# Token transposes of the last value pair moved to other PSUM banks beside the attention pipeline, and the second modulation chunk built earlier on the vector engine

A Trainium2 kernel in raw Bass, reviewed for correctness before it was run.

## The reference

~~~python
import math
import jax, jax.numpy as jnp
from jax import lax
import numpy as np
D_MODEL = 2048
BATCH = 1
SEQ = 512
DEPTH = 1
DEC_BATCH = 8
DEC_SEQ = 8
PAST_LEN = 256
PAGE_SIZE = 128
D_ATT = D_MODEL // 2
HD_A = 64
H_A = D_ATT // (2 * HD_A)
H_M = 4
D_MV = D_MODEL // 2
DV_M = D_MV // H_M
DK_M = DV_M // 2
D_MQK = H_M * DK_M
CHUNK = 64
QBLK = 128
EPS = 1e-6
SPLITS = (D_ATT, D_ATT, D_ATT, D_ATT, D_MQK, D_MQK, D_MV, D_MV, D_MV, H_M, H_M, D_MODEL, D_MODEL)
D_IN = 4 * D_ATT + 2 * D_MQK + 3 * D_MV + 2 * H_M + 2 * D_MODEL
kernel_name = 'hybrid_diffattn_mlstm_step'
def rmsnorm(x, g):
    xf = x.astype(jnp.float32)
    xf = xf * lax.rsqrt(jnp.mean(xf * xf, axis=-1, keepdims=True) + EPS)
    return (xf * g.astype(jnp.float32)).astype(x.dtype)
def split_in(u):
    idx = [int(i) for i in np.cumsum(SPLITS)[:-1]]
    return jnp.split(u, idx, axis=-1)
def alibi_slopes():
    return 2.0 ** (-8.0 * jnp.arange(1, H_A + 1, dtype=jnp.float32) / H_A)
def diff_attention(q, k, v, q_pos, k_pos, lam):
    s = jnp.einsum('bqhcd,bkhcd->bhcqk', q.astype(jnp.float32), k.astype(jnp.float32)) * (HD_A ** -0.5)
    dist = (q_pos[:, None] - k_pos[None, :]).astype(jnp.float32)
    bias = -alibi_slopes()[:, None, None, None] * dist[None, None]
    s = jnp.where(k_pos[None, :] <= q_pos[:, None], s + bias, -jnp.inf)
    p = jax.nn.softmax(s, axis=-1)
    a = p[:, :, 0] - lam * p[:, :, 1]
    return jnp.einsum('bhqk,bkhe->bqhe', a.astype(v.dtype), v)
def mlstm_chunk(carry, xs):
    C, n, m = carry
    q, k, v, ig, lf = xs
    L = q.shape[2]
    b = jnp.cumsum(lf, axis=-1)
    a = b + m[..., None]
    causal = jnp.tril(jnp.ones((L, L), dtype=bool))
    dmat = jnp.where(causal, b[..., :, None] - b[..., None, :] + ig[..., None, :], -jnp.inf)
    m_t = jnp.maximum(a, jnp.max(dmat, axis=-1))
    s = jnp.einsum('bhtk,bhsk->bhts', q, k) * jnp.exp(dmat - m_t[..., None])
    inter = jnp.exp(a - m_t)
    num = inter[..., None] * jnp.einsum('bhtk,bhvk->bhtv', q, C) + jnp.einsum('bhts,bhsv->bhtv', s, v)
    den = inter * jnp.einsum('bhtk,bhk->bht', q, n) + jnp.sum(s, axis=-1)
    h = num / jnp.maximum(jnp.abs(den), jnp.exp(-m_t))[..., None]
    m_new = m_t[..., -1]
    wk = jnp.exp(b[..., -1:] - b + ig - m_new[..., None])
    decay = jnp.exp(a[..., -1] - m_new)
    C_new = decay[..., None, None] * C + jnp.einsum('bhs,bhsv,bhsk->bhvk', wk, v, k)
    n_new = decay[..., None] * n + jnp.einsum('bhs,bhsk->bhk', wk, k)
    return (C_new, n_new, m_new), h
def mlstm(q, k, v, ig, lf, C0, n0, m0):
    B, T = q.shape[:2]
    L = math.gcd(T, CHUNK)
    nc = T // L
    def to_chunks(x):
        x = jnp.moveaxis(x.astype(jnp.float32), 2, 1)
        x = x.reshape(x.shape[:2] + (nc, L) + x.shape[3:])
        return jnp.moveaxis(x, 2, 0)
    xs = (to_chunks(q), to_chunks(k), to_chunks(v), to_chunks(ig), to_chunks(lf))
    carry0 = (C0.astype(jnp.float32), n0.astype(jnp.float32), m0.astype(jnp.float32))
    (C1, n1, m1), h = lax.scan(mlstm_chunk, carry0, xs)
    h = jnp.moveaxis(h, 0, 2).reshape(B, H_M, T, DV_M)
    return jnp.transpose(h, (0, 2, 1, 3)).astype(q.dtype), C1, n1, m1
def attend_prompt(q, k_rows, v_rows, lam):
    B, T = q.shape[:2]
    nb = T // QBLK
    k = k_rows.reshape(B, T, H_A, 2, HD_A)
    pos = jnp.arange(T, dtype=jnp.int32)
    qb = jnp.moveaxis(q.reshape(B, nb, QBLK, H_A, 2, HD_A), 1, 0)
    pb = pos.reshape(nb, QBLK)
    out = lax.map(lambda args: diff_attention(args[0], k, v_rows, args[1], pos, lam), (qb, pb))
    return jnp.moveaxis(out, 0, 1).reshape(B, T, H_A, 2 * HD_A)
def attend_sample(q, k_rows, v_rows, lam, cache_k, cache_v, page_table):
    Bd, T = q.shape[:2]
    past_len = page_table.shape[1] * PAGE_SIZE
    k_past = cache_k[page_table].reshape(Bd, past_len, H_A, 2 * HD_A)
    v_past = cache_v[page_table].reshape(Bd, past_len, H_A, 2 * HD_A)
    k_all = jnp.concatenate([k_past.astype(k_rows.dtype), k_rows], axis=1).reshape(Bd, past_len + T, H_A, 2, HD_A)
    v_all = jnp.concatenate([v_past.astype(v_rows.dtype), v_rows], axis=1)
    q_pos = past_len + jnp.arange(T, dtype=jnp.int32)
    k_pos = jnp.arange(past_len + T, dtype=jnp.int32)
    return diff_attention(q, k_all, v_all, q_pos, k_pos, lam)
def sublayer(x, c, attend, C0, n0, m0, lam, lam_init, w_ada, b_ada, norm_pre, norm_post, w_in,
             b_igate, b_fgate, attn_head_norm, mlstm_head_norm, w_br_a, w_br_m, w_out):
    B, T, _ = x.shape
    mod = jax.nn.silu(c) @ w_ada + b_ada
    shift, scale, gate = jnp.split(mod[:, None, :], 3, axis=-1)
    h = rmsnorm(x, norm_pre) * (1 + scale) + shift
    u = h @ w_in
    q_a, k_a, v_a, z_a, q_m, k_m, v_m, o_m, z_m, i_m, f_m, g_a, g_m = split_in(u)
    q_a = q_a.reshape(B, T, H_A, 2, HD_A)
    k_rows = k_a.reshape(B, T, H_A, 2 * HD_A)
    v_rows = v_a.reshape(B, T, H_A, 2 * HD_A)
    att = attend(q_a, k_rows, v_rows, lam)
    att = rmsnorm(att, attn_head_norm.reshape(H_A, 2 * HD_A)) * (1 - lam_init)
    y_a = (att.reshape(B, T, D_ATT) * jax.nn.silu(z_a)) @ w_br_a
    qm = q_m.reshape(B, T, H_M, DK_M)
    km = k_m.reshape(B, T, H_M, DK_M) * (DK_M ** -0.5)
    vm = v_m.reshape(B, T, H_M, DV_M)
    ig = (i_m + b_igate).astype(jnp.float32)
    lf = jax.nn.log_sigmoid((f_m + b_fgate).astype(jnp.float32))
    hm, C1, n1, m1 = mlstm(qm, km, vm, ig, lf, C0, n0, m0)
    hm = rmsnorm(hm, mlstm_head_norm.reshape(H_M, DV_M)).reshape(B, T, D_MV)
    y_m = (jax.nn.sigmoid(o_m) * hm * jax.nn.silu(z_m)) @ w_br_m
    y = (jax.nn.sigmoid(g_a) * y_a + jax.nn.sigmoid(g_m) * y_m) @ w_out
    out = x + gate * rmsnorm(y, norm_post)
    return out, k_rows, v_rows, C1, n1, m1
def setup_inputs(seed: int = 0) -> dict:
    key = jax.random.key(seed)
    ks = jax.random.split(key, 28)
    n_pages = PAST_LEN // PAGE_SIZE
    n_used = DEC_BATCH * n_pages
    n_pool = n_used + max(1, n_used // 4)
    page_table = jax.random.permutation(ks[0], n_pool)[:n_used].astype(jnp.int32).reshape(DEC_BATCH, n_pages)
    nrm = jax.random.normal
    f32 = jnp.float32
    return {
        'x_prompt': nrm(ks[1], (BATCH, SEQ, D_MODEL), f32),
        'x_sample': nrm(ks[2], (DEC_BATCH, DEC_SEQ, D_MODEL), f32),
        'cache_k': nrm(ks[3], (DEPTH, n_pool, PAGE_SIZE, H_A, 2 * HD_A), f32),
        'cache_v': nrm(ks[4], (DEPTH, n_pool, PAGE_SIZE, H_A, 2 * HD_A), f32),
        'state_C': 0.1 * nrm(ks[5], (DEPTH, DEC_BATCH, H_M, DV_M, DK_M), f32),
        'state_n': 0.5 * nrm(ks[6], (DEPTH, DEC_BATCH, H_M, DK_M), f32),
        'state_m': nrm(ks[7], (DEPTH, DEC_BATCH, H_M), f32),
        'page_table': page_table,
        'c_prompt': nrm(ks[8], (BATCH, D_MODEL), f32),
        'c_sample': nrm(ks[9], (DEC_BATCH, D_MODEL), f32),
        'w_ada': 0.5 * D_MODEL ** -0.5 * nrm(ks[10], (DEPTH, D_MODEL, 3 * D_MODEL), f32),
        'b_ada': 0.02 * nrm(ks[11], (DEPTH, 3 * D_MODEL), f32),
        'norm_pre': 1.0 + 0.05 * nrm(ks[12], (DEPTH, D_MODEL), f32),
        'norm_post': 1.0 + 0.05 * nrm(ks[13], (DEPTH, D_MODEL), f32),
        'w_in': D_MODEL ** -0.5 * nrm(ks[14], (DEPTH, D_MODEL, D_IN), f32),
        'b_igate': 0.1 * nrm(ks[15], (DEPTH, H_M), f32),
        'b_fgate': jnp.linspace(3.0, 6.0, H_M, dtype=f32) + 0.1 * nrm(ks[16], (DEPTH, H_M), f32),
        'lambda_q1': 0.1 * nrm(ks[17], (DEPTH, HD_A), f32),
        'lambda_k1': 0.1 * nrm(ks[18], (DEPTH, HD_A), f32),
        'lambda_q2': 0.1 * nrm(ks[19], (DEPTH, HD_A), f32),
        'lambda_k2': 0.1 * nrm(ks[20], (DEPTH, HD_A), f32),
        'attn_head_norm': 1.0 + 0.05 * nrm(ks[21], (DEPTH, D_ATT), f32),
        'mlstm_head_norm': 1.0 + 0.05 * nrm(ks[22], (DEPTH, D_MV), f32),
        'w_br_a': D_ATT ** -0.5 * nrm(ks[23], (DEPTH, D_ATT, D_MODEL), f32),
        'w_br_m': D_MV ** -0.5 * nrm(ks[24], (DEPTH, D_MV, D_MODEL), f32),
        'w_out': D_MODEL ** -0.5 * nrm(ks[25], (DEPTH, D_MODEL, D_MODEL), f32),
    }
def reference(x_prompt, x_sample, cache_k, cache_v, state_C, state_n, state_m, page_table, c_prompt, c_sample,
              w_ada, b_ada, norm_pre, norm_post, w_in, b_igate, b_fgate, lambda_q1, lambda_k1, lambda_q2,
              lambda_k2, attn_head_norm, mlstm_head_norm, w_br_a, w_br_m, w_out):
    xp, xs = x_prompt, x_sample
    kp_l, vp_l, Cp_l, np_l, mp_l = [], [], [], [], []
    ks_l, vs_l, Cs_l, ns_l, ms_l = [], [], [], [], []
    for layer in range(DEPTH):
        lam_init = 0.8 - 0.6 * math.exp(-0.3 * layer)
        lam = (jnp.exp(jnp.dot(lambda_q1[layer], lambda_k1[layer]).astype(jnp.float32))
               - jnp.exp(jnp.dot(lambda_q2[layer], lambda_k2[layer]).astype(jnp.float32)) + lam_init)
        weights = (w_ada[layer], b_ada[layer], norm_pre[layer], norm_post[layer], w_in[layer], b_igate[layer],
                   b_fgate[layer], attn_head_norm[layer], mlstm_head_norm[layer], w_br_a[layer], w_br_m[layer],
                   w_out[layer])
        B = xp.shape[0]
        C0 = jnp.zeros((B, H_M, DV_M, DK_M), jnp.float32)
        n0 = jnp.zeros((B, H_M, DK_M), jnp.float32)
        m0 = jnp.zeros((B, H_M), jnp.float32)
        xp, kp, vp, Cp, n_p, mp = sublayer(xp, c_prompt, attend_prompt, C0, n0, m0, lam, lam_init, *weights)
        ck, cv = cache_k[layer], cache_v[layer]
        att_s = lambda q, k, v, lm: attend_sample(q, k, v, lm, ck, cv, page_table)
        xs, k_s, v_s, Cs, n_s, ms = sublayer(xs, c_sample, att_s, state_C[layer], state_n[layer], state_m[layer],
                                             lam, lam_init, *weights)
        kp_l.append(kp); vp_l.append(vp); Cp_l.append(Cp); np_l.append(n_p); mp_l.append(mp)
        ks_l.append(k_s); vs_l.append(v_s); Cs_l.append(Cs); ns_l.append(n_s); ms_l.append(ms)
    return (xp, xs,
            jnp.stack(kp_l), jnp.stack(vp_l), jnp.stack(Cp_l), jnp.stack(np_l), jnp.stack(mp_l),
            jnp.stack(ks_l), jnp.stack(vs_l), jnp.stack(Cs_l), jnp.stack(ns_l), jnp.stack(ms_l))
_drawn_inputs = setup_inputs
def setup_inputs(seed=0):
    import zlib
    import numpy as np
    out = dict(_drawn_inputs(seed))
    spreads = {}
    factors = {'norm_post': 3.851,
     'b_igate': 8.0,
     'lambda_q1': 4.645,
     'lambda_k1': 8.0,
     'lambda_q2': 8.0,
     'lambda_k2': 8.0,
     'attn_head_norm': 4.725,
     'mlstm_head_norm': 6.974}
    for name, (base, spread) in spreads.items():
        noise = np.random.default_rng([zlib.crc32(name.encode()), seed]).standard_normal(out[name].shape)
        drawn = base * np.exp(spread * noise) if base else spread * noise
        out[name] = __import__('jax').numpy.asarray(drawn.astype(out[name].dtype))
    for name, factor in factors.items():
        out[name] = (out[name] * factor).astype(out[name].dtype)
    return out
~~~

## The kernel before

This version passed the check below.

Parts that the change does not touch are left out, as marked.

~~~python
import math
from contextlib import ExitStack
import concourse.bass as bass
from concourse import mybir
F32 = mybir.dt.float32
F32R = mybir.dt.float32r
I32 = mybir.dt.int32
ALU = mybir.AluOpType
ACT = mybir.ActivationFunctionType
AX = mybir.AxisListType
P = 128
D = 2048
KT = D // P
TP = 512
NB = 8
TS = 8
NS = NB * TS
T = TP + NS
HALF = T // 2
GSPLIT = 256
KG = KT // 2
V0 = 4 * KG - 4
QN = 4 * KG
NT = TP // P
HA = 8
DH = 64
HM = 4
DV = 256
DATT = HA * P
DMV = HM * DV
DMQK = HM * P
PAGES = 2
EPS = 1e-6
LAM_INIT = 0.8 - 0.6 * math.exp(-0.3 * 0)
NEG = -1e30
LOW = -3e38
SLOPE = [2.0 ** (-8.0 * (h + 1) / HA) for h in range(HA)]
COL_QA = 0
COL_KA = DATT
COL_VA = 2 * DATT
COL_ZA = 3 * DATT
COL_QM = 4 * DATT
COL_KM = COL_QM + DMQK
COL_VM = COL_KM + DMQK
COL_OM = COL_VM + DMV
COL_ZM = COL_OM + DMV
COL_IF = COL_ZM + DMV
COL_GA = COL_IF + 2 * HM
COL_GM = COL_GA + D
CW = 256
NG = KT // 2
LOOKAHEAD = 3
LAST_ORDER = (0, 4, 1, 2, 3)
RING = 4
A0 = 11 * NG + 5
STEPS = HA * NT
AW = 512
AQ = 4
ADA_CHUNKS = 8
ADA_SLOTS = 4
ADA_N = ADA_CHUNKS * AQ
GATE_CHUNKS = 4
GATE_LOADS = {NG * (5 + i) + at: (ADA_CHUNKS + 1 + i) * AQ + r for i in range(GATE_CHUNKS - 1) for r, at in enumerate((5, 6, 8, 10))}
GATE_LOADS.update({NG * 4 + 7: ADA_N + 2, NG * 5: ADA_N + 3})
PH_PAIRS = [(COL_QA, 4), (COL_KA, 4), (COL_VA, 4), (COL_QM, 4), (COL_VM, 4), (COL_ZA, 4), (COL_OM, 4), (COL_ZM, 4)]
PAIRS1 = 32
S_F = PAIRS1 * NG
QW = 4 * P
BR_BLOCKS = (4, 4, 0, 0)
BR_BEFORE = (0, 6, 12, 14)
FQ = 4
FGRAN = 3 * KT
S_G = S_F + FQ * FGRAN
S_END = S_G + FQ * KT
MATS = [(i, kind, S_F + FGRAN * i + first, n) for i in range(FQ) for kind, first, n in
# ... lines 76 to 96 left out
def build(nc, x_prompt, x_sample, cache_k, cache_v, state_C, state_n, state_m, page_table, c_prompt, c_sample,
# ... lines 98 to 104 left out
    row_scratch = nc.dram_tensor("row_scratch", [2, HM, TP], F32, kind="Internal").ap()
    y_scratch = nc.dram_tensor("y_scratch", [KT, P, T], F32, kind="Internal").ap()
    ctx = ExitStack()
    with ctx:
# ... lines 109 to 124 left out
        def ps(name, shape):
            return ctx.enter_context(nc.psum_tensor(name, shape, F32))
        def sem(name):
            return ctx.enter_context(nc.semaphore(name))
# ... lines 129 to 206 left out
        V_PRE, V_POST, V_ADA, V_HA, V_HM = 0, 16, 32, 80, 88
# ... lines 208 to 365 left out
        def _(sp):
# ... lines 367 to 379 left out
            def gate_load(n):
                i, r = n // AQ - ADA_CHUNKS, n % AQ
                sp.wait_ge(ada_used, n - ADA_SLOTS + 1)
                if n == ADA_N + 2:
                    for cb in range(2):
                        sp.wait_ge(bank_free[cb], V0 + 4)
                col = 2 * D + i * AW
                for half in range(2):
# ... lines 388 to 459 left out
            for nth, tt in enumerate(LAST_ORDER):
                dst = y_prompt[0, tt * P:(tt + 1) * P, :] if tt < NT else y_sample.rearrange("b t d -> (b t) d")
                for half in range(2):
                    sp.wait_ge(fin_done, 2 * nth + half + 1)
                    cols = slice(half * D // 2, (half + 1) * D // 2)
                    sp.dma_start(dst[:, cols], y_tok[0:dst.shape[0], tt, cols]).then_inc(stores, 16)
            sp.wait_ge(stores, 32 * (NT + 1))
        @nc_block.tensor
        def _(pe):
            def mm(out, lhsT, rhs, start=True, stop=True):
                return nc.tensor.matmul(out, lhsT, rhs, start=start, stop=stop, skip_group_check=True)
            def granule(slot, hi, lo, kt, first, last, free, second=None, rows=None):
                done = None
                for cb in range(2):
                    if cb and rows is not None:
                        ada_rows(mod_rows, rows, AQ)
                    if first and free is not None:
                        pe.wait_ge(bank_free[cb], free)
                    for t in range(2):
                        if t and not cb and second is not None:
                            pe.wait_ge(*second)
                        wh = w_hi[:, slot, t, cb * P:(cb + 1) * P]
                        wl = w_lo[:, slot, t, cb * P:(cb + 1) * P]
                        for n, (w, h) in enumerate(((wh, hi), (wh, lo), (wl, hi))):
                            for a in range(2):
                                done = mm(gemm[:, cb, a, 0:HALF], w, h[:, kt + t, a * HALF:(a + 1) * HALF],
                                          start=first and t == 0 and n == 0, stop=last and t == 1 and n == 2)
                    if last and cb == 0:
                        done.then_inc(block0_done, 1)
                done.then_inc(gemm_used, 1)
            def to_tokens(src, ready, free, dst=None):
                pe.wait_ge(*ready)
                pe.wait_ge(*free)
                for j in range(NT):
                    nc.tensor.transpose(bank_s[:, 0, j * P:(j + 1) * P], src[:, j * P:(j + 1) * P], ident[:])
                nc.tensor.transpose(bank_s[0:NS, 1, 0:P], src[:, TP:T], ident[:]).then_inc(dst, 1)
            def ada_round(n):
                c, r = n // AQ, n % AQ
                if r == 0 and c:
                    pe.wait_ge(row_out, c)
                pe.wait_ge(ada_ready[n % ADA_SLOTS], 32 * (n // ADA_SLOTS + 1))
                for t in range(AQ):
                    done = mm(bank_a[32 * t:32 * t + 32, 0:AW], c_pad[:, AQ * r + t, :], ada_slot(n)[:, t, :],
                              start=r == 0, stop=r == AQ - 1)
                done.then_inc(ada_used, 1)
            def ada_rows(rows, n, blocks):
                pe.wait_ge(row_out, n + 1)
                if not isinstance(n, int) or n:
                    pe.wait_ge(mod_done, n)
                for b in range(blocks):
                    done = nc.tensor.transpose(bank_o[:, b * P:(b + 1) * P], rows[:, b * P:(b + 1) * P], ident[:])
                done.then_inc(row_tp, 1)
            pe.wait_ge(const_ready, 1)
            pe.wait_ge(in_c, 32)
            for kt in range(KT):
                done = nc.tensor.transpose(bank_a[:, kt * 9:(kt + 1) * 9], c_rows[:, kt * P:(kt + 1) * P], ident[0:9, 0:9])
            done.then_inc(ct_ready, 1)
            def x_to_features(tt):
                pe.wait_ge(x_normed, tt + 1)
                n = P if tt < NT else NS
# ... lines 520 to 570 left out
            pe.wait_ge(in_vec, 16 * 5)
            nc.tensor.transpose(bank_o[:, 0:96], vec_in[:], ident[0:96, 0:96]).then_inc(ct_ready, 1)
            x_to_features(1)
            x_to_features(2)
# ... lines 575 to 597 left out
            for g in range(NG):
# ... lines 599 to 603 left out
                if g == 4:
                    pe.wait_ge(mod_done, ADA_CHUNKS + GATE_CHUNKS)
                    pe.wait_ge(gate_vec, 4)
                    pe.wait_ge(tok_done, 8)
                    pe.wait_ge(const_ready, 3)
                    for i in range(NT):
                        mm(bank_o[0:HM, i * P:TP], lf[:, i, :], tri[:, 0:TP - i * P], start=i == 0, stop=i == NT - 1)
                    mm(bank_a[0:HM, 0:NS], lf[0:NS, NT, :], tri_bd[:])
                    for i in range(NT):
                        nc.tensor.transpose(bank_s[0:HM, 1, i * P:(i + 1) * P], gt[:, i, 0:HM], ident[:])
                    nc.tensor.transpose(bank_a[0:HM, NS:2 * NS], gt[0:NS, NT, 0:HM], ident[0:NS, 0:NS]).then_inc(rows_ps, 1)
            with pe.Fori(9, 11) as p:
                for g in range(NG):
# ... lines 617 to 621 left out
            def scores(s):
                h, qb = s // NT, s % NT
                n = (qb + 1) * P
                if s:
                    pe.wait_ge(sc_max, s)
                for c in range(2):
                    done = mm(bank_s[:, c, 0:n], q_att[c * DH:(c + 1) * DH, h, qb * P:n], k_att[c * DH:(c + 1) * DH, h, 0:n])
                done.then_inc(sc_ps, 1)
            def weights_t(s):
                qb = s % NT
                pe.wait_ge(a_ready, s + 1)
                if s:
                    pe.wait_ge(at_sb, s)
                for kb in range(qb + 1):
                    done = nc.tensor.transpose(bank_a[:, kb * P:(kb + 1) * P], e_map[:, s % 2, 0, kb * P:(kb + 1) * P], ident[:])
                done.then_inc(at_ps, 1)
            def values(s):
                h, qb = s // NT, s % NT
                pe.wait_ge(at_sb, s + 1)
                if s:
                    pe.wait_ge(pv_sb, s)
                for kb in range(qb + 1):
                    done = mm(bank_o[:, 0:P], v_att[:, kb, h * P:(h + 1) * P], a_t[:, kb * P:(kb + 1) * P],
                              start=kb == 0, stop=kb == qb)
                done.then_inc(pv_ps, 1)
            for x in range(11 * NG, 16 * NG):
                p, g = x // NG, x % NG
                in_granule(p, g)
                if 0 <= x - A0 - 2 < STEPS:
                    weights_t(x - A0 - 2)
                if 0 <= x - A0 - 3 < STEPS:
                    values(x - A0 - 3)
                if p in (11, 12) and g < 2:
                    if p == 12:
                        pe.wait_ge(sc_max, x - A0)
                    to_tokens(stage[:, g, :], (bank_free[g], V0 + p), (tok_done, 2 * (p - 5) + g), tok_ps)
                    if p == 12:
                        pe.wait_ge(tok_done, 2 * (p - 5) + g + 1)
                if x == A0:
                    pe.wait_ge(k_kept, HA)
                if x == 11 * NG + 4:
                    pe.wait_ge(rows_exp, 1)
                    pe.wait_ge(tok_done, 14)
                    for i in range(NT + 1):
                        n = P if i < NT else NS
                        nc.tensor.transpose(bank_s[0:n, 1, 4 * i:4 * i + 4], row_g[:, i * P:i * P + n], ident[0:HM, 0:HM])
                        nc.tensor.transpose(bank_s[0:n, 1, 32 + 4 * i:36 + 4 * i], row_y[:, i * P:i * P + n], ident[0:HM, 0:HM])
                    nc.tensor.transpose(bank_s[0:NB, 1, 64:68], row_s[:, 3 * NS:3 * NS + NB], ident[0:HM, 0:HM]).then_inc(rows_tok_ps, 1)
                    pe.wait_ge(rows_tok, 1)
                if 0 <= x - A0 < STEPS:
                    scores(x - A0)
            def keys_t(b, half):
                pe.wait_ge(in_k, 32 * (b + 1))
                if b or half:
                    pe.wait_ge(kt_sb, 2 * b + half)
                if not half and b:
                    pe.wait_ge(an_r, 2 * b - 1)
                if not b and not half:
                    pe.wait_ge(sc_max, STEPS)
                for j in range(4):
                    for pg in range(PAGES):
                        h = 4 * half + j
# ... lines 684 to 686 left out
            def scores_s(b):
# ... lines 688 to 692 left out
                else:
                    pe.wait_ge(at_sb, STEPS)
                for hh in range(2):
                    for j in range(4):
# ... lines 697 to 705 left out
            def weights_s(b):
# ... lines 707 to 712 left out
                for kb in range(PAGES):
                    nc.tensor.transpose(bank_o[:, kb * P:(kb + 1) * P], e_smp[:, kb * P:(kb + 1) * P], ident[:])
                nc.tensor.transpose(bank_o[0:NS, 2 * P:3 * P], e_smp[:, 2 * P:2 * P + NS], ident[:]).then_inc(as_ps, 1)
            def values_s(b):
                pe.wait_ge(as_sb, b + 1)
# ... lines 718 to 762 left out
            for x in range(16 * NG, 24 * NG):
# ... lines 764 to 780 left out
                if c < 32:
# ... lines 782 to 786 left out
                    if c % 4 == 3:
                        pe.wait_ge(kt_sb, 2 * b + 2)
                        if p >= 17:
                            pe.wait_ge(tok_done, 17 + 2 * (p - 17) + g // 4)
                        norm_sum(b, bank_s[:, 0, :])
                if d >= 0:
# ... lines 793 to 808 left out
                    if 2 <= q < 6:
                        if q == 3:
                            if hd:
                                pe.wait_ge(mst_sb, hd)
                            else:
                                pe.wait_ge(tok_done, 24)
                                pe.wait_ge(pvs_sb, NB)
                        if q > 2:
# ... lines 817 to 821 left out
            def smp_bcast(hd):
# ... lines 823 to 825 left out
                pe.wait_ge(in_n0, 16)
                nc.tensor.transpose(bank_o[:, 192:192 + NB], n0[:, hd, :], ident[0:NB, 0:NB]).then_inc(sb_ps, 1)
            def smp_states_t(hd, lot):
                pe.wait_ge(in_c0[lot], 64 * (hd + 1))
# ... lines 830 to 909 left out
            def wide_granule(m, slot, of, first, last):
                hi, lo, both = of
                for b in range(4):
                    if first:
                        pe.wait_ge(bank_free[b // 2], V0 + 32 + (2 * m - 1 + b % 2 if m else 0))
                    wh, wl = (w[:, b * P:(b + 1) * P] for w in wide(slot))
                    for n, (w, h) in enumerate(((wh, hi), (wh, lo), (wl, hi))):
# ... lines 917 to 950 left out
            def out_quad(q, kts):
                m = 4 * FQ + q
                for kt in range(kts):
# ... lines 954 to 959 left out
                    for tt in range(NT):
                        if first:
                            pe.wait_ge(bank_free[tt // 2], V0 + 32 + 2 * m - 1 + tt % 2)
                        rows = slice(tt * P, (tt + 1) * P)
                        for n, (h, w) in enumerate(((hi, wh), (lo, wh), (hi, wl))):
# ... lines 965 to 992 left out
        def _(act):
# ... lines 994 to 1003 left out
            def block_ready(p, cb):
                act.wait_ge(*((block0_done, V0 + p + 1) if cb == 0 else (gemm_used, NG * (p + 1))))
            def inv_root(dst, src, scale, signal, nth, bias=None):
                go(dst, src, ACT.Ln, scale=scale, bias=eps[:, 0:1] if bias is None else bias).then_inc(signal, 1)
                act.wait_ge(signal, 2 * nth + 1)
                go(dst, dst, ACT.Exp, scale=-0.5).then_inc(signal, 1)
            act.dma_start(c_rows[0:1, :], c_prompt).then_inc(in_c, 16)
            act.dma_start(c_rows[1:9, :], c_sample).then_inc(in_c, 16)
            for dst, src in ((V_PRE, norm_pre), (V_POST, norm_post), (V_ADA, b_ada), (V_HA, attn_head_norm), (V_HM, mlstm_head_norm)):
                n = src.shape[1] // P
                act.dma_start(vec_in[dst:dst + n, :], src[0].rearrange("(n p) -> n p", p=P)).then_inc(in_vec, 16)
            act.wait_ge(pad_ready, 1)
            act.dma_start(w_pad[:, :, 0:8], w_in2[:, COL_IF:COL_IF + 8].rearrange("(k p) c -> p k c", p=P)).then_inc(in_wif, 16)
# ... lines 1017 to 1042 left out
            for n in range(QN):
# ... lines 1044 to 1046 left out
                if c == 0:
                    for cb in range(2):
                        act.wait_ge(*((block0_done, n + 1) if cb == 0 else (gemm_used, n + 1)))
                        go(halves(q_acc[2 * v + cb][:]), block(cb), scale=DH ** -0.5).then_inc(bank_free[cb], 1)
                split_hi((n + LOOKAHEAD) % RING, (n + LOOKAHEAD) // RING, n + LOOKAHEAD)
            def to_stage(dst, p, cb, n, scale=1.0):
                block_ready(p, cb)
                act.wait_ge(tok_ps, n)
                go(halves(dst[:, cb, :]), block(cb), scale=scale).then_inc(bank_free[cb], 1)
            for g in range(NG):
                ahead(4, g)
# ... lines 1058 to 1065 left out
            for cb in range(2):
                block_ready(4, cb)
                go(halves(stage[:, cb, :]), block(cb)).then_inc(bank_free[cb], 1)
            with act.Fori(5, 8) as p:
                for g in range(NG):
# ... lines 1071 to 1080 left out
            for x in range(11 * NG, 16 * NG):
# ... lines 1082 to 1090 left out
                if 0 <= s < STEPS:
                    n = (s % NT + 1) * P
                    act.wait_ge(at_ps, s + 1)
                    if s:
                        act.wait_ge(pv_ps, s)
                    go(a_t[:, 0:n], bank_a[:, 0:n]).then_inc(at_sb, 1)
                s = x - A0 - 4
                if 0 <= s < STEPS:
# ... lines 1099 to 1101 left out
                if 0 <= s < STEPS:
                    n = (s % NT + 1) * P
                    act.wait_ge(sc_max, s + 1)
                    for c in range(2):
                        done = go(e_map[:, s % 2, c, 0:n], e_map[:, s % 2, c, 0:n], ACT.Exp, bias=nmx[:, s % 2, c:c + 1],
                                  accum_out=rsum[:, s % 2, c:c + 1])
                    done.then_inc(sc_exp, 1)
                if g == NG - 1:
                    for cb in range(2):
                        block_ready(p, cb)
                        if p == 11:
                            act.wait_ge(tok_ps, 13 + cb)
                            dst, scale = stage[:, cb, :], 1.0
                        elif p < 14:
                            dst, scale = q_mls[:, 2 * (p - 12) + cb, :], 1.0
                        else:
                            dst, scale = k_mls[:, 2 * (p - 14) + cb, :], P ** -0.5
                        go(halves(dst), block(cb), scale=scale).then_inc(bank_free[cb], 1)
            for x in range(16 * NG, 24 * NG):
                p, g = x // NG, x % NG
# ... lines 1122 to 1177 left out
                if g == NG - 1:
# ... lines 1179 to 1182 left out
                    for cb in range(2):
                        block_ready(p, cb)
                        if p < 20:
                            act.wait_ge(tok_ps, 16 + 2 * (p - 16) + cb - 1)
                            if p == 16:
                                act.wait_ge(sc_max, STEPS)
                            go(halves(v_stage[:, cb, :]), block(cb)).then_inc(bank_free[cb], 1)
                        else:
                            if p > 20:
# ... lines 1192 to 1198 left out
            for x in range(24 * NG, 28 * NG):
# ... lines 1200 to 1229 left out
                if g == NG - 1:
                    for cb in range(2):
                        block_ready(p, cb)
                        act.wait_ge(z_used, 2 * (p - 20) + cb - 1)
                        go(halves(z_act[:, cb, :]), block(cb), ACT.Tanh, scale=0.5).then_inc(bank_free[cb], 1)
            act.wait_ge(sss_ps, HM)
            inv_root(d_s[:], bank_a[:, 384:384 + NS], 1.0 / DV, sr_ready, HM - 1)
# ... lines 1237 to 1280 left out
            def square(m, q, tt, before):
                act.wait_ge(block0_done, V0 + 32 + 4 * m + tt + 1)
                if before:
                    act.wait_ge(yq_done, before)
                go(y_junk[:], gemm[:, tt // 2, tt % 2, :], ACT.Square, accum_out=y_ssq[:, tt, q:q + 1]).then_inc(yq_done, 1)
            act.wait_ge(c_outs[0], 64 * HM)
            for x in range(S_F, S_END):
# ... lines 1288 to 1312 left out
                elif kt == n - 1:
                    for b in range(4):
                        if kind in ("ga", "gm"):
                            if kind == "ga" and b == 0 and i:
                                act.wait_ge(y_stored, 64 * i)
                            act.wait_ge(block0_done, V0 + 32 + 4 * m + b + 1)
                            go((g_a if kind == "ga" else g_m)[:, b, 0:TP], gemm[:, b // 2, b % 2, :], ACT.Tanh, scale=0.5).then_inc(bank_free[b // 2], 1)
                        if kind == "out":
                            square(m, i, b, 5 * i + b)
                    copy_s(m, x)
        @nc_block.vector
        def _(dve):
            V = nc.vector
# ... lines 1326 to 1343 left out
            def norm_x(tt):
# ... lines 1345 to 1348 left out
                V.tensor_scalar(x_tile[tt][0:n, :], x_tile[tt][0:n, :], rinv[0:n, tt:tt + 1], None, ALU.mult)\
                 .then_inc(x_normed, 1)
            def row_copy(dst, src, p):
                dve.wait_ge(ada_used, AQ * (p + 1))
                V.tensor_copy(dst, src).then_inc(row_out, 1)
            def quarters(b, blocks):
                return bank_o[:, b * P:(b + blocks) * P].rearrange("p (b t x) -> p b x t", t=AQ, x=32)[:, :, 0:9, :]
# ... lines 1356 to 1367 left out
            def ss_rows(c):
                row_copy(mod_rows[:], bank_a[:, 0:AW], c)
            def ss_out(c):
                dve.wait_ge(row_tp, c + 1)
                for part in range(2):
# ... lines 1373 to 1384 left out
            def q_sum(c, v, n, cb):
                dve.wait_ge(*((block0_done, 4 * c + v + 1) if cb == 0 else (gemm_used, n + 1)))
                acc = q_acc[2 * v + cb]
                dst = acc[:] if c < KG - 1 else q_att[:, 2 * v + cb, :]
                V.scalar_tensor_tensor(halves(dst), block(cb), DH ** -0.5, halves(acc[:]), ALU.mult, ALU.add).then_inc(bank_free[cb], 1)
            norm_x(0)
            norm_x(1)
# ... lines 1392 to 1406 left out
            dve.wait_ge(x_out_d, 2 * (NT + 1))
            def make_h(j):
                dve.wait_ge(mod_done, j + 1)
                for t in range(2):
                    kt = 2 * j + t
                    link(V.tensor_scalar(s1[:, t, :], mod_ss[:, KT + kt, :], 1.0, vec_t[:, V_PRE + kt:V_PRE + kt + 1], ALU.add, ALU.mult))
                if j:
                    dve.wait_ge(gates_mm, j)
                    dve.wait_ge(h_hi_made, 2 * j)
                    dve.wait_ge(h_lo_made, 2 * j)
                for t in range(2):
                    kt = 2 * j + t
                    x3 = xn_t[:, kt, TP:T].rearrange("p (b t) -> p b t", b=NB)
                    h3 = h_tmp[:, t, TP:T].rearrange("p (b t) -> p b t", b=NB)
                    V.tensor_scalar(h_tmp[:, t, 0:TP], xn_t[:, kt, 0:TP], s1[:, t, 0:1], mod_ss[:, kt, 0:1], ALU.mult, ALU.add)
                    link(V.tensor_tensor(h3, x3, bcast(s1[:, t, 1:9], TS), ALU.mult))
                    V.tensor_tensor(h3, h3, bcast(mod_ss[:, kt, 1:9], TS), ALU.add).then_inc(h_made, 1)
            make_h(0)
            h_low(0)
            for n in range(1, LOOKAHEAD):
                early_lo(n)
            for n in range(QN):
                c, v = n // 4, n % 4
                more = c < KG - 1
                if v == 3 and more:
                    h_low(c + 1)
                early_lo(n + LOOKAHEAD)
                if c:
                    q_sum(c, v, n, 0)
                if v == (1 if c else 2) and more:
                    ss_out(c + 1)
                    if not c:
                        make_h(1)
                if c:
                    q_sum(c, v, n, 1)
                if v == (0 if c else 1) and more:
                    ss_rows(c + 1)
                if n == QN - 4:
                    dve.wait_ge(gates_mm, NG)
                    V.tensor_copy(g_rows[0:2 * 32, :], bank_s[0:2 * 32, 1, 0:GSPLIT + NS])
                    V.tensor_copy(g_rows[2 * 32:P, :], bank_s[2 * 32:P, 1, 0:GSPLIT + NS]).then_inc(gate_vec, 1)
            def keep(p, cb, blk):
                dve.wait_ge(bank_free[cb], V0 + p + 1)
                V.tensor_copy(k_att[:, blk, :], stage[:, cb, :]).then_inc(k_kept, 1)
            def tok_k(n):
                dve.wait_ge(tok_ps, n + 1)
                if not isinstance(n, int) or n:
                    dve.wait_ge(k_out, 32 * n)
                V.tensor_copy(k_tok[:, 0:NT, :], bank_s[:, 0, :].rearrange("p (a k) -> p a k", a=NT))
                V.tensor_copy(k_tok[0:NS, NT, :], bank_s[0:NS, 1, 0:P]).then_inc(tok_done, 1)
            def tok_v(prompt, sample, n, blk):
                dve.wait_ge(tok_ps, n + 1)
                V.tensor_copy(prompt[:, :, bass.ds(blk * P, P)], bank_s[:, 0, :].rearrange("p (a k) -> p a k", a=NT))
                V.tensor_copy(sample[:, bass.ds(blk * P, P)], bank_s[0:NS, 1, 0:P]).then_inc(tok_done, 1)
            for g in range(NG):
                ahead(4, g)
                if g == 0:
                    dve.wait_ge(gates_mm, NG + 1)
                    dve.wait_ge(in_small, 64)
                    link(V.memset(gt[:], 0.0))
                    V.tensor_tensor(gt[:, 0:NT, :], bank_s[:, 0, 0:8 * NT].rearrange("p (a c) -> p a c", c=8),
                                    bias8[:].unsqueeze(1).to_broadcast([P, NT, 8]), ALU.add)
                    link(V.tensor_tensor(gt[0:NS, NT, :], bank_s[0:NS, 0, 8 * NT:8 * NT + 8], bias8[0:NS, :], ALU.add))
                    V.scalar_tensor_tensor(lf[:], gt[:, :, HM:8], -1.0, gt[:, :, HM:8], ALU.mult, ALU.max).then_inc(gate_vec, 1)
                    V.tensor_scalar(lf2[:], gt[:, :, HM:8], 0.0, None, ALU.min)
                    dve.wait_ge(in_lam, 64)
                    for n in range(2):
                        link(V.tensor_tensor(lam_p[:], lam_v[:, 2 * n, :], lam_v[:, 2 * n + 1, :], ALU.mult))
                        link(V.tensor_reduce(lam_s[:, n:n + 1], lam_p[:], AX.X, ALU.add))
                    V.tensor_scalar(g02[:], vec_t[:, V_HA:V_HA + HA], 1.0 - LAM_INIT, None, ALU.mult).then_inc(lam_dot, 1)
                if g == 2:
                    dve.wait_ge(gate_act, 1)
                    V.tensor_scalar(lf[:], lf[:], 1.0, None, ALU.add).then_inc(gate_vec, 1)
                    dve.wait_ge(lam_exp, 1)
                    link(V.tensor_tensor(neglam[:, 0:1], lam_s[:, 3:4], lam_s[:, 2:3], ALU.subtract))
                    link(V.tensor_scalar(neglam[:, 0:1], neglam[:, 0:1], -LAM_INIT, None, ALU.add))
                if g == 4:
                    dve.wait_ge(gate_act, 2)
# ... lines 1485 to 1498 left out
            for p in range(5, 8):
                k_pair(p)
            def running_max(k, src, dst):
                V.tensor_copy(dst[:, 0:k], src[:, 0:k])
                d3, s3 = (r[:, TP:T].rearrange("p (b t) -> p b t", b=NB) for r in (dst, src))
# ... lines 1504 to 1537 left out
                for g in range(NG):
                    ahead(p, g)
                    if g in (1, 2):
                        tok_v(v_att, v_smp[0:NS, :], 2 * (p - 5) + g - 1, 2 * (p - 9) + g - 1)
            def mls_finish(hd):
                dve.wait_ge(mr_ready, 2 * hd + 2)
                for r in range(2):
                    blk = 2 * hd + r
                    done = V.scalar_tensor_tensor(hm[:, blk, 0:TP], hm[:, blk, 0:TP], vec_t[:, V_HM + blk:V_HM + blk + 1], hm_sq[:, 0, :],
                                                  ALU.mult, ALU.mult)
                done.then_inc(mh_done, 1)
            def weigh_keys(hd):
                link(V.tensor_tensor(wkm_lot[:], wkm[:, 0:4], wkm[:, 4:8], ALU.add))
                V.tensor_tensor(kw_s[:], k_tok_s[:].unsqueeze(1).to_broadcast([NS, 4, P]),
                                bcast(wkm_lot[:], P), ALU.mult).then_inc(kw_ready, 1)
            def smp_finish(hd):
                dve.wait_ge(sr_ready, 2 * hd + 2)
                for r in range(2):
                    blk = 2 * hd + r
                    done = V.scalar_tensor_tensor(hm[:, blk, TP:T], hm[:, blk, TP:T], vec_t[:, V_HM + blk:V_HM + blk + 1], d_s[:],
                                                  ALU.mult, ALU.mult)
                done.then_inc(shm_done, 1)
            for x in range(11 * NG, 16 * NG):
                p, g = x // NG, x % NG
                if p in (11, 12) and g in (1, 2):
                    tok_v(v_att, v_smp[0:NS, :], 2 * (p - 5) + g - 1, 2 * (p - 9) + g - 1)
                if x == 11 * NG + 5:
                    dve.wait_ge(rows_tok_ps, 1)
                    V.tensor_copy(g_tok[:, 0:NT, :], bank_s[:, 1, 0:16].rearrange("p (a h) -> p a h", h=HM))
                    V.tensor_copy(g_tok[0:NS, NT, :], bank_s[0:NS, 1, 16:20])
                    V.tensor_copy(wk_tok[:, 0:NT, :], bank_s[:, 1, 32:48].rearrange("p (a h) -> p a h", h=HM))
                    V.tensor_copy(wk_tok[0:NS, NT, :], bank_s[0:NS, 1, 48:52])
                    V.tensor_copy(dec_tok[:], bank_s[0:NB, 1, 64:68]).then_inc(rows_tok, 1)
                s = x - A0 - 1
                if 0 <= s < STEPS:
                    n = (s % NT + 1) * P
                    if s == 0:
                        dve.wait_ge(dist_made, 1)
                        dve.wait_ge(k_out, 32 * HA)
                    if s % NT == 0:
                        link(V.tensor_scalar(alibi[:], dist[:], -SLOPE[s // NT], None, ALU.mult))
                    dve.wait_ge(sc_ps, s + 1)
                    if s > 1:
                        dve.wait_ge(at_ps, s - 1)
                    for c in range(2):
                        link(V.tensor_tensor_reduce(e_map[:, s % 2, c, 0:n], bank_s[:, c, 0:n], alibi[:, TP - n:TP], 1.0, LOW,
                                                    ALU.add, ALU.max, mx[:, s % 2, c:c + 1]))
                    V.tensor_scalar(nmx[:, s % 2, :], mx[:, s % 2, :], -1.0, None, ALU.mult).then_inc(sc_max, 1)
                s = x - A0 - 2
                if 0 <= s < STEPS:
                    n = (s % NT + 1) * P
# ... lines 1589 to 1595 left out
            for x in range(16 * NG, 24 * NG):
# ... lines 1597 to 1706 left out
                if g == NG - 1 and p >= 20:
                    if p == 20:
                        dve.wait_ge(an_sq, 9)
                    for cb in range(2):
                        blk = 2 * (p - 20) + cb
                        dve.wait_ge(z_tanh, blk + 1)
                        V.scalar_tensor_tensor(halves(z_act[:, cb, :]), halves(z_act[:, cb, :]), 1.0, block(cb), ALU.add, ALU.mult)\
                         .then_inc(bank_free[cb], 1)
                        dve.wait_ge(bank_free[cb], V0 + p + 1)
                        V.scalar_tensor_tensor(att[:, blk, :], z_act[:, cb, :], 0.5, att[:, blk, :], ALU.mult, ALU.mult).then_inc(z_used, 1)
            for x in range(24 * NG, 28 * NG):
# ... lines 1718 to 1762 left out
                if g == NG - 1:
                    for cb in range(2):
                        blk = 2 * (p - 24) + cb
                        dve.wait_ge(bank_free[cb], V0 + p + 1)
                        V.tensor_scalar(o_smp[:, blk, :], z_act[:, cb, TP:T], 1.0, None, ALU.add)
                        V.scalar_tensor_tensor(hm[:, blk, 0:TP], z_act[:, cb, 0:TP], 1.0, hm[:, blk, 0:TP], ALU.add, ALU.mult).then_inc(z_used, 1)
# ... lines 1769 to 1775 left out
            for p in range(28, 32):
# ... lines 1777 to 1790 left out
                for cb in range(2):
                    blk = 2 * (p - 28) + cb
                    dve.wait_ge(z_tanh, 2 * (p - 24) + cb + 1)
                    V.scalar_tensor_tensor(halves(z_act[:, cb, :]), halves(z_act[:, cb, :]), 1.0, block(cb), ALU.add, ALU.mult)\
                     .then_inc(bank_free[cb], 1)
                    dve.wait_ge(bank_free[cb], V0 + p + 1)
                    dve.wait_ge(br_lo, had + bras)
                    V.scalar_tensor_tensor(z_act[:, cb, :], z_act[:, cb, :], 0.25, hm[:, blk, :], ALU.mult, ALU.mult).then_inc(prod_ready, 1)
# ... lines 1799 to 1806 left out
            def mix(kind, m):
                for b in range(4):
                    dve.wait_ge(block0_done, V0 + 32 + 4 * m + b + 1)
                    dve.wait_ge(bank_free[b // 2], V0 + 32 + 2 * (m - 2) + b % 2 + 1)
                    g = (g_a if kind == "ya" else g_m)[:, b, 0:TP]
                    ins = V.scalar_tensor_tensor(g, g, 1.0, gemm[:, b // 2, b % 2, :], ALU.add, ALU.mult)
                    ins.then_inc(bank_free[b // 2], 1)
                    if kind == "ym":
                        dve.wait_ge(bank_free[b // 2], V0 + 32 + 2 * m + b % 2 + 1)
                        V.tensor_tensor(g_a[:, b, 0:TP], g_a[:, b, 0:TP], g, ALU.add).then_inc(mix_ready, 1)
            def halves_sum(dst, m):
                dve.wait_ge(s_folded, m + 1)
                dve.wait_ge(s_used, 2 * m)
                V.tensor_reduce(dst, bank_s[:, 1, :].rearrange("p (b h t) -> p b t h", b=4, h=2), AX.X, ALU.add).then_inc(s_used, 1)
            def mix_s(kind, m):
                s_sum = s_copy[:, 0:4 * NS].rearrange("p (b t) -> p b t", b=4)
# ... lines 1823 to 1832 left out
            def gated(q, tt, squared):
                dve.wait_ge(yq_done, squared)
                dve.wait_ge(gate_rows, 3 * q + 3)
                V.tensor_tensor(y_tok[:, tt, q * QW:(q + 1) * QW], gemm[:, tt // 2, tt % 2, :], y_gate[:, 0, :], ALU.mult).then_inc(bank_free[tt // 2], 1)
            def gated_s(q):
                dve.wait_ge(yq_done, 5 * q + (5 if q < FQ - 1 else 2))
# ... lines 1839 to 1903 left out
        def _(pool):
            G = nc.gpsimd
# ... lines 1906 to 1971 left out
            with pool.Fori(0, HA) as n:
                pool.wait_ge(tok_done, n + 1)
                pool.dma_start(k_prompt[0, 0].rearrange("(a p) h e -> p a h e", p=P)[:, :, bass.ds(n, 1), :].rearrange("p a h e -> p a (h e)"),
                               k_tok[:, 0:NT, :]).then_inc(k_out, 16)
# ... lines 1976 to 2005 left out
            G.memset(qrow[:, 0:1], 0.0).then_inc(dist_made, 1)
            pool.wait_ge(tok_done, 16)
            pool.dma_start(v_prompt[0, 0].rearrange("(a p) h e -> p a (h e)", p=P), v_att[:]).then_inc(v_out, 16)
            pool.dma_start(v_sample[0].rearrange("b t h e -> (b t) (h e)"), v_smp[0:NS, :]).then_inc(v_out, 16)
# ... lines 2010 to 2126 left out
_IN = ["x_prompt", "x_sample", "cache_k", "cache_v", "state_C", "state_n", "state_m", "page_table", "c_prompt", "c_sample",
       "w_ada", "b_ada", "norm_pre", "norm_post", "w_in", "b_igate", "b_fgate", "lambda_q1", "lambda_k1", "lambda_q2",
       "lambda_k2", "attn_head_norm", "mlstm_head_norm", "w_br_a", "w_br_m", "w_out"]
_OUT = [(1, TP, D), (NB, TS, D), (1, 1, TP, HA, P), (1, 1, TP, HA, P), (1, 1, HM, DV, P), (1, 1, HM, P), (1, 1, HM),
        (1, NB, TS, HA, P), (1, NB, TS, HA, P), (1, NB, HM, DV, P), (1, NB, HM, P), (1, NB, HM)]
def kernel(**inputs):
# ... lines 2133 to 2137 left out
    for name in _IN:
        a = np.ascontiguousarray(inputs[name])
        arrays["in_" + name] = a
        args.append(nc.dram_tensor("in_" + name, a.shape, mybir.dt.from_np(a.dtype), kind="ExternalInput").ap())
    for n, shape in enumerate(_OUT):
        args.append(nc.dram_tensor(f"out_{n}", shape, F32, kind="ExternalOutput").ap())
# ... lines 2144 to 2147 left out
~~~

## The change

The last two value blocks (pair 12) are transposed to token order while prompt attention is already running. Sending them through `bank_a` and a spare column range of `bank_o` keeps `bank_s` free, so `scores` no longer has to wait for the evacuation. A `tok_done` wait before `weights_t` protects the borrowed space. In the first query pass, `ss_out(1)` and `make_h(1)` now run ahead of the low-part split of a later weight granule, so the tensor engine gets its second activation chunk sooner.

~~~diff
--- before.py
+++ after.py
@@ -486,14 +486,14 @@
                                           start=first and t == 0 and n == 0, stop=last and t == 1 and n == 2)
                     if last and cb == 0:
                         done.then_inc(block0_done, 1)
                 done.then_inc(gemm_used, 1)
-            def to_tokens(src, ready, free, dst=None):
+            def to_tokens(src, ready, free, dst=None, banks=(bank_s[:, 0, :], bank_s[:, 1, :])):
                 pe.wait_ge(*ready)
                 pe.wait_ge(*free)
                 for j in range(NT):
-                    nc.tensor.transpose(bank_s[:, 0, j * P:(j + 1) * P], src[:, j * P:(j + 1) * P], ident[:])
-                nc.tensor.transpose(bank_s[0:NS, 1, 0:P], src[:, TP:T], ident[:]).then_inc(dst, 1)
+                    nc.tensor.transpose(banks[0][:, j * P:(j + 1) * P], src[:, j * P:(j + 1) * P], ident[:])
+                nc.tensor.transpose(banks[1][0:NS, 0:P], src[:, TP:T], ident[:]).then_inc(dst, 1)
             def ada_round(n):
                 c, r = n // AQ, n % AQ
                 if r == 0 and c:
                     pe.wait_ge(row_out, c)
@@ -647,17 +647,19 @@
             for x in range(11 * NG, 16 * NG):
                 p, g = x // NG, x % NG
                 in_granule(p, g)
                 if 0 <= x - A0 - 2 < STEPS:
+                    if p == 12 and 1 <= g < 3:
+                        pe.wait_ge(tok_done, 2 * (p - 5) + g)
                     weights_t(x - A0 - 2)
                 if 0 <= x - A0 - 3 < STEPS:
                     values(x - A0 - 3)
-                if p in (11, 12) and g < 2:
-                    if p == 12:
-                        pe.wait_ge(sc_max, x - A0)
+                if p == 11 and g < 2:
                     to_tokens(stage[:, g, :], (bank_free[g], V0 + p), (tok_done, 2 * (p - 5) + g), tok_ps)
-                    if p == 12:
-                        pe.wait_ge(tok_done, 2 * (p - 5) + g + 1)
+                if p == 12 and g < 2:
+                    pe.wait_ge(at_sb, x - A0 - 1)
+                    to_tokens(stage[:, g, :], (bank_free[g], V0 + p), (tok_done, 2 * (p - 5) + g), tok_ps,
+                              (bank_a[:], bank_o[:, P:2 * P]))
                 if x == A0:
                     pe.wait_ge(k_kept, HA)
                 if x == 11 * NG + 4:
                     pe.wait_ge(rows_exp, 1)
@@ -1429,15 +1431,16 @@
                 c, v = n // 4, n % 4
                 more = c < KG - 1
                 if v == 3 and more:
                     h_low(c + 1)
+                if n == 2:
+                    ss_out(1)
+                    make_h(1)
                 early_lo(n + LOOKAHEAD)
                 if c:
                     q_sum(c, v, n, 0)
-                if v == (1 if c else 2) and more:
+                if c and v == 1 and more:
                     ss_out(c + 1)
-                    if not c:
-                        make_h(1)
                 if c:
                     q_sum(c, v, n, 1)
                 if v == (0 if c else 1) and more:
                     ss_rows(c + 1)
@@ -1453,12 +1456,12 @@
                 if not isinstance(n, int) or n:
                     dve.wait_ge(k_out, 32 * n)
                 V.tensor_copy(k_tok[:, 0:NT, :], bank_s[:, 0, :].rearrange("p (a k) -> p a k", a=NT))
                 V.tensor_copy(k_tok[0:NS, NT, :], bank_s[0:NS, 1, 0:P]).then_inc(tok_done, 1)
-            def tok_v(prompt, sample, n, blk):
+            def tok_v(prompt, sample, n, blk, banks=(bank_s[:, 0, :], bank_s[:, 1, :])):
                 dve.wait_ge(tok_ps, n + 1)
-                V.tensor_copy(prompt[:, :, bass.ds(blk * P, P)], bank_s[:, 0, :].rearrange("p (a k) -> p a k", a=NT))
-                V.tensor_copy(sample[:, bass.ds(blk * P, P)], bank_s[0:NS, 1, 0:P]).then_inc(tok_done, 1)
+                V.tensor_copy(prompt[:, :, bass.ds(blk * P, P)], banks[0].rearrange("p (a k) -> p a k", a=NT))
+                V.tensor_copy(sample[:, bass.ds(blk * P, P)], banks[1][0:NS, 0:P]).then_inc(tok_done, 1)
             for g in range(NG):
                 ahead(4, g)
                 if g == 0:
                     dve.wait_ge(gates_mm, NG + 1)
@@ -1558,10 +1561,12 @@
                                                   ALU.mult, ALU.mult)
                 done.then_inc(shm_done, 1)
             for x in range(11 * NG, 16 * NG):
                 p, g = x // NG, x % NG
-                if p in (11, 12) and g in (1, 2):
+                if p == 11 and g in (1, 2):
                     tok_v(v_att, v_smp[0:NS, :], 2 * (p - 5) + g - 1, 2 * (p - 9) + g - 1)
+                if p == 12 and g in (1, 2):
+                    tok_v(v_att, v_smp[0:NS, :], 2 * (p - 5) + g - 1, 2 * (p - 9) + g - 1, (bank_a[:], bank_o[:, P:2 * P]))
                 if x == 11 * NG + 5:
                     dve.wait_ge(rows_tok_ps, 1)
                     V.tensor_copy(g_tok[:, 0:NT, :], bank_s[:, 1, 0:16].rearrange("p (a h) -> p a h", h=HM))
                     V.tensor_copy(g_tok[0:NS, NT, :], bank_s[0:NS, 1, 16:20])
~~~

## The check

The check is the build for the chip, then a run in the instruction-level simulator with its race detector on. The run must end, and the outputs must be finite and agree with the reference within bounds. The ways it can end:

A. it passes
B. a data race: two accesses to the same memory (SBUF, PSUM or DRAM) that nothing orders, a PSUM bank conflict among them
C. a semaphore race: a wait that different increments can meet, or an increment or clear that is not ordered with a wait and can change what the wait sees
D. deadlock or hang: instructions wait on each other for ever, whether the build finds the cycle, the simulator stops, or the run times out
E. NaN or inf turns up in an output or on the way
F. wrong values: finite, but they differ from the reference by more than the check allows
G. a read of memory that was never written or still holds another tile's data, or an access out of bounds
H. the build refuses the kernel: no space, an operand or instruction that the hardware rules do not allow, or a check of the builder such as low-precision accumulation
I. the chip stops the program with an error

## The review, before the run

Constants: NG=8, A0=93, V0=28, STEPS=32. Pair 12, g=0 and 1, is x=96 and 97.

**Tensor engine order**
- x=96: `weights_t(1)`, `values(0)`, wait `at_sb`≥2, `to_tokens` n=14, `scores(3)`.
- x=97: wait `tok_done`≥15, `weights_t(2)`, `values(1)`, wait `at_sb`≥3, `to_tokens` n=15, `scores(4)`.
- x=98: wait `tok_done`≥16, `weights_t(3)`, `values(2)`.

**`bank_a`: safe.** `pe.wait_ge(at_sb, x - A0 - 1)` gives 2 and 3, so the scalar engine has copied the weights just transposed. The vector engine reads after `tok_ps`≥15 and 16. The next `weights_t` follows `tok_done`≥15 and 16. Gate rounds that use `bank_a` belong to earlier pairs.

**`bank_s`: safe.** Pair 12 no longer touches it. `scores` keeps its `sc_max` wait, and pair 11 still drains before x=92 through `tok_done`≥14.

**`bank_o`: least trusted.** `values(s)` writes `bank_o[:, 0:P]`, and its reader releases it through `pv_sb`. That reader is apparently the scalar block at `s = x - A0 - 4`, whose body is not shown. The new transpose writes `bank_o[0:NS, P:2*P]`: other columns, but the same 2 KiB bank and partitions 0–63.

At x=96 `values(0)` has only just been issued. The waits before the transpose are `at_sb`≥2, `bank_free[0]`≥40 and `tok_done`≥14. None covers `pv_sb`≥1, which the tensor engine first waits for inside `values(1)` at x=97.

On the scalar engine the weights copy for s=1 raises `at_sb` to 2, and the evacuation of `values(0)` comes later in its program. Meeting the new wait therefore does not show that `bank_o[:, 0:P]` has been read. At x=97 the same holds: `at_sb`≥3 does not imply `pv_sb`≥2.

A tensor write and another engine's read of one bank in the same quadrants are thus unordered, twice. The Trainium skill page "PSUM — Partial Sum Buffer" says such an access collides even at disjoint columns and must be guarded by bank and quadrant. The old code avoided it: it borrowed only `bank_s`, after `sc_max`≥x−A0. A `pv_sb` wait of x−A0−2 before the transposes would close it.

Vector reads of the borrowed columns against later `values` writes are ordered, because `tok_done` is awaited ahead of `weights_t` and `values`. No bytes overlap, so values should be right if only bytes are compared.

**Deadlock: none found.** The weights copy for s=1 needs `at_ps`≥2 and `pv_ps`≥1, both produced before the new wait at x=96. If that copy sits in scalar iteration 97, its look-ahead needs at most granule 96, already issued. The vector engine does `tok_v` first in iteration 97, and that needs only `tok_ps`≥15 from x=96. x=97 and x=98 follow the same pattern.

**Counts: safe.** `tok_ps` and `tok_done` still rise by one per block, to 14 after pair 11 and 16 after pair 12. Later waits (`tok_done` 16 on the pool engine, `tok_ps` 15 and 16 for `v_stage`) are unchanged. `v_att` blocks 6 and 7 are used from s=24, long after `tok_done`≥16.

**Shapes: safe.** `bank_a[:]` must be 512 columns for the rearrange, and `bank_a[..., 0:AW]` uses 512. `banks[1][0:NS, 0:P]` stays inside columns 128–255 and is fully written before it is read. Transposes only touch written-bits outside an open accumulation group, since `values` has already issued its last matmul.

**Early modulation: safe.** `ss_rows(1)` still runs at n=1. Whatever `ss_out(1)` and `make_h(1)` need from the tensor engine must precede granule 4, which itself needs that activation chunk. That work needs only weight splits up to 4, and the deferred split is 5. For c≥1 the order is unchanged, and each call still happens exactly once.

**Numerics:** the same copies and transposes, through other banks.

The remaining doubt is whether the race detector judges PSUM by bank or by byte.

A 0.39, B 0.50, C 0.02, D 0.04, E 0.01, F 0.01, G 0.01, H 0.01, I 0.01
Forecast: B

## The result

The version failed with a data race.

~~~text
PsumBankConflict: PSUM bank conflict (core 0): PE WRITE(bank_o) and the earlier Activation READ(bank_o) both use PSUM bank 7, partitions 0-31, and nothing orders them: the earlier instruction is Activation instruction #181 and engine PE is only synchronized with Activation instructions through #180. Two engines may not access one 2048-byte PSUM bank within the same 32-partition quadrant at the same time, reads included and whether or not their bytes overlap (here partitions 0-127 on Activation and 0-63 on PE): the bank is one single-ported RAM per partition and the hardware does not arbitrate. On trn2 the NEFF runs to completion and NRT reports TRAINIUM_NC_ERROR_TYPE_PSUM_COLLISION (NRT_EXEC_COMPLETED_WITH_ERR, code 1004), a colliding read can return corrupted data and a colliding Activation or DVE write is mostly dropped; measured for every pairing of a PE write, an Activation read or write and a DVE read or write in one block, clean across quadrants and across banks. Order the two with a semaphore wait, or put them on different banks. (neuron-cc's scheduler fences such pairs, in a pass concourse does not run; Tile serializes the accesses to each PSUM bank.)
Prior Instruction I-13959 : ACT Activation wait:S[pv_ps]>=1 out=[dt.float32@att_56_set:[[4608, 128], [1, 128]]] in=[dt.float32@bank_o_set:[[512, 128], [1, 128]], 0, 1, 0] func=ActivationFunctionType.Copy  update:S[pv_sb]++1
Current Instruction I-4514 :  PE Matmult out=[dt.float32@bank_o_set+128:[[512, 64], [1, 128]]] in=[dt.float32@ident_102_set:[[128, 128], [1, 128]], dt.float32@stage_138_set+512:[[1152, 128], [1, 64]]] start_tensor_calc=True stop_tensor_calc=True is_transpose=True tile_size=(128, 64) tile_position=(0, 0)  update:S[tok_ps]++1
~~~

## The repair

A later version passed the same check. Against the failing version:

~~~diff
--- before.py
+++ after.py
@@ -481,23 +481,25 @@
                         wh = w_hi[:, slot, t, cb * P:(cb + 1) * P]
                         wl = w_lo[:, slot, t, cb * P:(cb + 1) * P]
                         for n, (w, h) in enumerate(((wh, hi), (wh, lo), (wl, hi))):
                             for a in range(2):
                                 done = mm(gemm[:, cb, a, 0:HALF], w, h[:, kt + t, a * HALF:(a + 1) * HALF],
                                           start=first and t == 0 and n == 0, stop=last and t == 1 and n == 2)
                     if last and cb == 0:
                         done.then_inc(block0_done, 1)
                 done.then_inc(gemm_used, 1)
-            def to_tokens(src, ready, free, dst=None, banks=(bank_s[:, 0, :], bank_s[:, 1, :])):
+            def to_tokens(src, ready, free, dst=None, banks=(bank_s[:, 0, :], bank_s[:, 1, :]), second=None):
                 pe.wait_ge(*ready)
                 pe.wait_ge(*free)
                 for j in range(NT):
                     nc.tensor.transpose(banks[0][:, j * P:(j + 1) * P], src[:, j * P:(j + 1) * P], ident[:])
+                if second is not None:
+                    pe.wait_ge(*second)
                 nc.tensor.transpose(banks[1][0:NS, 0:P], src[:, TP:T], ident[:]).then_inc(dst, 1)
             def ada_round(n):
                 c, r = n // AQ, n % AQ
                 if r == 0 and c:
                     pe.wait_ge(row_out, c)
                 pe.wait_ge(ada_ready[n % ADA_SLOTS], 32 * (n // ADA_SLOTS + 1))
                 for t in range(AQ):
                     done = mm(bank_a[32 * t:32 * t + 32, 0:AW], c_pad[:, AQ * r + t, :], ada_slot(n)[:, t, :],
                               start=r == 0, stop=r == AQ - 1)
@@ -652,19 +654,19 @@
                         pe.wait_ge(tok_done, 2 * (p - 5) + g)
                     weights_t(x - A0 - 2)
                 if 0 <= x - A0 - 3 < STEPS:
                     values(x - A0 - 3)
                 if p == 11 and g < 2:
                     to_tokens(stage[:, g, :], (bank_free[g], V0 + p), (tok_done, 2 * (p - 5) + g), tok_ps)
                 if p == 12 and g < 2:
                     pe.wait_ge(at_sb, x - A0 - 1)
                     to_tokens(stage[:, g, :], (bank_free[g], V0 + p), (tok_done, 2 * (p - 5) + g), tok_ps,
-                              (bank_a[:], bank_o[:, P:2 * P]))
+                              (bank_a[:], bank_o[:, P:2 * P]), (pv_sb, x - A0 - 2))
                 if x == A0:
                     pe.wait_ge(k_kept, HA)
                 if x == 11 * NG + 4:
                     pe.wait_ge(rows_exp, 1)
                     pe.wait_ge(tok_done, 14)
                     for i in range(NT + 1):
                         n = P if i < NT else NS
                         nc.tensor.transpose(bank_s[0:n, 1, 4 * i:4 * i + 4], row_g[:, i * P:i * P + n], ident[0:HM, 0:HM])
                         nc.tensor.transpose(bank_s[0:n, 1, 32 + 4 * i:36 + 4 * i], row_y[:, i * P:i * P + n], ident[0:HM, 0:HM])
~~~

## Which parts matter

Each of these was run through the same check:

- only the part of the repair at lines 490 to 490 (from `def to_tokens(src, ready, free, dst=None, banks=(bank_s[:, 0, :], bank`) of the failing version: failed with a data race, as before
- the repair without its part at lines 495 to 495 (from `nc.tensor.transpose(banks[1][0:NS, 0:P], src[:, TP:T], ident[:]).then_`) of the failing version: failed with a data race, as before
- the repair without its part at lines 661 to 661 (from `(bank_a[:], bank_o[:, P:2 * P]))`) of the failing version: failed with a data race, as before

## Why

**The fault.** The change sends the fifth transpose of each pair-12 block into `bank_o[:, P:2 * P]`. That bank is already in use: `values(s)` writes `bank_o[:, 0:P]`, and the scalar engine copies those columns out. The columns differ, but the 2 KiB bank is the same and the partitions overlap.

The waits placed directly ahead of the new transposes are `pe.wait_ge(at_sb, x - A0 - 1)` and the two inside `to_tokens`, on `bank_free[g]` and `tok_done`. None of them says that the scalar engine has read `bank_o`. That read raises `pv_sb`.

**The trip.** With NG = 8 and A0 = 93, pair 12 starts at x = 96. The failing instruction reads `stage_138_set+512`. A row of `stage` is 1152 = 2 × 576 floats, so offset 512 is `src[:, TP:T]` of half 0. Its output is `bank_o_set+128`, and in the code shown only pair 12 transposes `stage` into `bank_o`, so this is g = 0, x = 96.

The tensor engine's order at x = 96 is:
- `weights_t(1)`.
- `values(0)`, which raises `pv_ps` to 1.
- The wait `at_sb` ≥ 2.
- Four transposes into `bank_a`.
- The transpose into `bank_o`.

The earlier access waits for `pv_ps>=1`, reads columns 0–127 of `bank_o`, writes `att` and raises `pv_sb`. It is the evacuation of `values(0)`.

The second weights copy on the scalar engine raises `at_sb` to 2, and it waits only for `at_ps` and `pv_ps`. The tool says the tensor engine is synchronized "through #180" while the read is "#181". That fits #180 being this copy and #181 the evacuation right after it. The body of that evacuation is left out, so the numbering is inferred. The first tensor-engine wait on `pv_sb` ≥ 1 is inside `values(1)`, at x = 97.

The same gap recurs at x = 97, where `at_sb` ≥ 3 does not imply `pv_sb` ≥ 2. A third pair of accesses had the same hole: `tok_v` on the vector engine reads `bank_o` once `tok_ps` ≥ 15, and nothing in the code shown ordered that with the scalar read either. The tool stopped at the first conflict, so neither was shown on its own.

**The repair.** `to_tokens` gains a `second` wait, placed after the `bank_a` transposes and just before the `bank_o` transpose. The caller passes `(pv_sb, x - A0 - 2)`: 1 at x = 96 and 2 at x = 97. The scalar read itself raises `pv_sb`, so its completion is what is awaited.

This cures the race rather than hiding it. It also orders the vector engine's read, because `tok_ps` rises only after the wait. The repaired run ended, so the wait adds no deadlock.

The wait line and the argument at the call are both needed: leaving either out failed with a data race, as before. The new parameter alone changes nothing. It only carries the wait, and the repair without it is not run.

**Left as they were.** The `bank_a` redirection, the `tok_done` wait before `weights_t`, the `tok_v` banks and the earlier `ss_out(1)` and `make_h(1)` stand unchanged in the passing version.

**Not settled.** No run shows whether the output values of the failing version were otherwise right, or how much time the added wait costs.

## On a chip

It could do harm on a chip: the Trainium skill page "PSUM — Partial Sum Buffer" reports that a TensorE write overlapping a ScalarE read in one bank and quadrant raises `PSUM_COLLISION` (status 1004), even at disjoint columns, and that colliding reads mostly return wrong data. Here the read fills `att`, so the attention output could be corrupted. Whether the two instructions actually overlap in time on silicon is not shown.

## The review in hindsight

The review was right, and the deciding step was asking which semaphore stands for the read of `bank_o`, instead of accepting the new `at_sb` wait as cover: "None covers `pv_sb`≥1, which the tensor engine first waits for inside `values(1)` at x=97." It judged the bank as a whole, not the columns. It named the trip the tool message confirms, and it proposed the wait value x−A0−2 that the repair uses.

There is one real gap. It checked the vector engine's read of the borrowed columns only against later `values` writes, and did not set it against the scalar engine's outstanding read of the same bank. Two reads by different engines also conflict. In the failing version `tok_v` waits for `tok_ps` ≥ 15 and 16, which did not depend on `pv_sb` ≥ 1 and 2, so in the code shown that pair was unordered too. The single wait closes it.

Its placement of the reader at `s = x - A0 - 4` rested on a heading whose body is left out, and the review marked it as apparent. The tool message confirms the engine and both semaphores.

## What to carry to other kernels

When a change borrows spare columns of a PSUM bank, list every engine that touches any part of that bank in the same 32-partition quadrants, readers included. Order the borrower with the semaphore that the existing reader itself raises. A wait on an earlier instruction of the reader's engine does not cover a read that comes later in that engine's program. Then check the borrowed data's own reader against the bank's other readers and writers as well, since two reads by different engines also conflict.
